# A change to a kernel

A Trainium2 kernel in Tile. Each change is traced through the code before it is run; then its result is given, and at the end why.

## The inputs

From the reference program:

~~~python
D_MODEL = 2048
BATCH = 1
SEQ = 512
DEPTH = 1
DEC_BATCH = 8
DEC_SEQ = 1
PAST_LEN = 4096
PAGE_SIZE = 128
MIX_WIDTH = D_MODEL
DN_WIDTH = MIX_WIDTH // 2
DN_HEADS = 8
DN_HEAD_DIM = DN_WIDTH // DN_HEADS
CONV_W = 4
CHUNK = 64
POOL_WIDTH = MIX_WIDTH - DN_WIDTH
POOL_WINDOWS = (2, 4, 8, 16)
N_POOL_GROUPS = len(POOL_WINDOWS)
POOL_GROUP = POOL_WIDTH // N_POOL_GROUPS
POOL_BUF = max(POOL_WINDOWS) - 1
D_FF = -(-8 * D_MODEL // (3 * 256)) * 256
IN_COLS = 4 * DN_WIDTH + 2 * DN_HEADS + POOL_WIDTH
EPS = 1e-6
kernel_name = "hymba_gdn_pool_decoder_step"
_drawn_inputs = setup_inputs
def setup_inputs(seed: int = 0) -> dict:
    key = jax.random.key(seed)
    ks = jax.random.split(key, 20)
    f32 = jnp.float32
    def nrm(k, shape, scale):
        return jax.random.normal(k, shape, f32) * scale
    x_prompt = nrm(ks[0], (BATCH, SEQ, D_MODEL), 1.0)
    x_sample = nrm(ks[1], (DEC_BATCH, DEC_SEQ, D_MODEL), 1.0)
    state_delta = nrm(ks[2], (DEPTH, DEC_BATCH, DN_HEADS, DN_HEAD_DIM, DN_HEAD_DIM), DN_HEAD_DIM ** -0.5)
    state_conv = nrm(ks[3], (DEPTH, DEC_BATCH, CONV_W - 1, 3 * DN_WIDTH), 1.0)
    state_pool = nrm(ks[4], (DEPTH, DEC_BATCH, POOL_BUF, POOL_WIDTH), 1.0)
    norm_mix = 1.0 + nrm(ks[5], (DEPTH, D_MODEL), 0.02)
    w_in = nrm(ks[6], (DEPTH, D_MODEL, IN_COLS), D_MODEL ** -0.5)
    conv_w = nrm(ks[7], (DEPTH, CONV_W, 3 * DN_WIDTH), CONV_W ** -0.5)
    a_log = jnp.log(jax.random.uniform(ks[8], (DEPTH, DN_HEADS), f32, 1.0, 16.0))
    dt = jnp.exp(jax.random.uniform(ks[9], (DEPTH, DN_HEADS), f32, math.log(1e-3), math.log(1e-1)))
    dt_bias = dt + jnp.log(-jnp.expm1(-dt))
    dn_norm = 1.0 + nrm(ks[10], (DEPTH, DN_HEAD_DIM), 0.02)
    w_pool = nrm(ks[11], (DEPTH, N_POOL_GROUPS, POOL_GROUP, POOL_GROUP), POOL_GROUP ** -0.5)
    pool_scale = 1.0 + nrm(ks[12], (DEPTH, POOL_WIDTH), 0.1)
    w_out = nrm(ks[13], (DEPTH, MIX_WIDTH, D_MODEL), (2 * DEPTH * MIX_WIDTH) ** -0.5)
    norm_ffn = 1.0 + nrm(ks[14], (DEPTH, D_MODEL), 0.02)
    w_gate_up = nrm(ks[15], (DEPTH, D_MODEL, 2 * D_FF), D_MODEL ** -0.5)
    w_down = nrm(ks[16], (DEPTH, D_FF, D_MODEL), (2 * DEPTH * D_FF) ** -0.5)
    norm_final = 1.0 + nrm(ks[17], (D_MODEL,), 0.02)
    return {"x_prompt": x_prompt, "x_sample": x_sample,
            "state_delta": state_delta, "state_conv": state_conv, "state_pool": state_pool,
            "norm_mix": norm_mix, "w_in": w_in, "conv_w": conv_w, "a_log": a_log,
            "dt_bias": dt_bias, "dn_norm": dn_norm, "w_pool": w_pool, "pool_scale": pool_scale,
            "w_out": w_out, "norm_ffn": norm_ffn, "w_gate_up": w_gate_up, "w_down": w_down,
            "norm_final": norm_final}
def setup_inputs(seed=0):
    import zlib
    import numpy as np
    out = dict(_drawn_inputs(seed))
    spreads = {}
    factors = {'dn_norm': 8.0, 'norm_ffn': 5.457, 'norm_final': 2.816}
    for name, (base, spread) in spreads.items():
        noise = np.random.default_rng([zlib.crc32(name.encode()), seed]).standard_normal(out[name].shape)
        drawn = base * np.exp(spread * noise) if base else spread * noise
        out[name] = __import__('jax').numpy.asarray(drawn.astype(out[name].dtype))
    for name, factor in factors.items():
        out[name] = (out[name] * factor).astype(out[name].dtype)
    return out
~~~

## The kernel

This version passes the check below. Parts that the changes do not touch are left out, as marked.

~~~python
from contextlib import ExitStack
import concourse.bass as bass
import concourse.tile as tile
from concourse import mybir
from concourse._compat import with_exitstack
from concourse.masks import make_identity
F32 = mybir.dt.float32
F32R = mybir.dt.float32r
I32 = mybir.dt.int32
AF = mybir.ActivationFunctionType
ALU = mybir.AluOpType
AX = mybir.AxisListType
PSUM = bass.MemoryType.PSUM
DRAM = bass.MemoryType.DRAM
P = 128
D = 2048
KT = D // P
NB = 8
SEQ = 512
NTOK = NB + SEQ
H = 8
NCH = 4
FF = 5632
FT = FF // P
EPS = 1e-6
POOLBUF = 15
CHUNKS = ((0, 264), (264, 520))
GROUPS = (11, 11, 11, 11)
HG = 8
BUFS = {
# ... lines 31 to 33 left out
SKEW = 3
AHEAD = 2000
@with_exitstack
def decoder_kernel(ctx, tc, x_prompt, x_sample, state_delta, state_conv, state_pool, norm_mix, w_in,
                   conv_w, a_log, dt_bias, dn_norm, w_pool, pool_scale, w_out, norm_ffn, w_gate_up,
                   w_down, norm_final, y_prompt, y_sample, nd_prompt, nc_prompt, np_prompt,
                   nd_sample, nc_sample, np_sample):
    nc = tc.nc
    te, act, dve, pool, sp = nc.tensor, nc.scalar, nc.vector, nc.gpsimd, nc.sync
    const = ctx.enter_context(tc.tile_pool(name="const", bufs=1))
    dram = ctx.enter_context(tc.tile_pool(name="dram", bufs=1, space=DRAM))
    ps_mm = ctx.enter_context(tc.tile_pool(name="ps_mm", bufs=3, space=PSUM))
    ps_dn = ctx.enter_context(tc.tile_pool(name="ps_dn", bufs=5, space=PSUM))
    wpl = ctx.enter_context(tc.tile_pool(name="wpl", bufs=3))
    big = ctx.enter_context(tc.tile_pool(name="big", bufs=1))
    def pst():
        return ps_dn.tile([P, 512], F32, tag="dn", name="dn")
    ident = const.tile([P, P], F32, name="ident")
    make_identity(nc, ident)
    ones = const.tile([P, P], F32, name="ones")
    pool.memset(ones, 1.0)
    triu = const.tile([P, P], F32, name="triu")
    pool.affine_select(out=triu, in_=ones, compare_op=ALU.is_ge, fill=0.0, base=0,
                       pattern=[[1, P]], channel_multiplier=-1)
    stril = const.tile([P, P], F32, name="stril")
    pool.affine_select(out=stril, in_=ones, compare_op=ALU.is_gt, fill=0.0, base=0,
                       pattern=[[-1, P]], channel_multiplier=1)
    mneg = const.tile([P, P], F32, name="mneg")
# ... lines 62 to 64 left out
    striu = const.tile([P, P], F32, name="striu")
    pool.affine_select(out=striu, in_=ones, compare_op=ALU.is_gt, fill=0.0, base=0,
                       pattern=[[1, P]], channel_multiplier=-1)
    i32 = const.tile([P, 32], F32, name="i32")
    s32 = const.tile([P, 32], F32, name="s32")
    for q in range(4):
        r = slice(32 * q, 32 * q + 32)
        pool.tensor_copy(i32[r, :], ident[r, r])
        pool.tensor_copy(s32[r, :], striu[r, r])
    mhalf = const.tile([P, 8], F32, name="mhalf")
    pool.memset(mhalf, -0.5)
    epst = const.tile([P, 1], F32, name="epst")
    pool.memset(epst, EPS)
    xh = big.tile([P, KT, NTOK], F32R, name="xh")
    xl = big.tile([P, KT, NTOK], F32R, name="xl")
    mixa = big.tile([P, 8, NTOK], F32, name="mixa")
    mixb = big.tile([P, 8, NTOK], F32, name="mixb")
    mix = [mixa[:, k, :] for k in range(8)] + [mixb[:, k, :] for k in range(8)]
    xhk = [xh[:, k, :] for k in range(KT)]
    xlk = [xl[:, k, :] for k in range(KT)]
    xs_d = dram.tile([KT, P, NTOK], F32, name="xs_d")
    def granule(view, k0, n, mcols):
        raw = wpl.tile([P, HG * P], F32, tag="raw", name="raw")
        hi = wpl.tile([P, HG * P], F32R, tag="hi", name="hi")
        lo = wpl.tile([P, HG * P], F32R, tag="lo", name="lo")
        f = n * mcols
        with tc.high_priority(offset=AHEAD):
            sp.dma_start(raw[:, :f].rearrange("p (k c) -> p k c", k=n), view[:, k0:k0 + n, :])
            act.copy(hi[:, :f], raw[:, :f])
            dve.tensor_tensor(lo[:, :f], raw[:, :f], hi[:, :f].bitcast(F32), op=ALU.subtract)
        return (hi[:, :f].rearrange("p (k c) -> p k c", k=n),
                lo[:, :f].rearrange("p (k c) -> p k c", k=n))
    def weights(view, K):
        ng = -(-K // HG)
        sizes = [K // ng + (1 if i < K % ng else 0) for i in range(ng)]
        out = []
        k0 = 0
        for n in sizes:
            hi, lo = granule(view, k0, n, P)
            for j in range(n):
                out.append((hi[:, j, :], lo[:, j, :]))
            k0 += n
        return out
    def product(w, hi, lo, evict, korder=None):
        K = len(w)
        ks = list(range(K)) if korder is None else korder
        acc = [ps_mm.tile([P, c1 - c0], F32, tag="mm", name="mm") for c0, c1 in CHUNKS]
        def step(ci, i):
            c0, c1 = CHUNKS[ci]
            k = ks[i]
            wh, wl = w[k]
            te.matmul(acc[ci], wh, hi[k][:, c0:c1], start=(i == 0), stop=False)
            te.matmul(acc[ci], wh, lo[k][:, c0:c1], start=False, stop=False)
            te.matmul(acc[ci], wl, hi[k][:, c0:c1], start=False, stop=(i == K - 1))
            if i == K - 1:
                with tc.high_priority(offset=AHEAD):
                    evict(ci, c0, c1, acc[ci])
        for i in range(K + SKEW):
            if i < K:
                step(0, i)
            if i >= SKEW:
                step(1, i - SKEW)
    def split(hi, lo, src):
        act.copy(hi, src)
        dve.tensor_tensor(lo, src, hi.bitcast(F32), op=ALU.subtract)
    def pow_mhalf(out, src):
        n = src.shape[0]
        pool.tensor_tensor(out, src, mhalf[:n, :src.shape[1]], op=ALU.pow)
    def rsqrt_wide(r, v, t):
        act.activation(t, v, AF.Sqrt)
        dve.reciprocal(r, t)
        dve.tensor_tensor(t, v, r, op=ALU.mult)
        dve.tensor_tensor(t, t, r, op=ALU.mult)
        dve.tensor_scalar(t, t, -0.5, 1.5, op0=ALU.mult, op1=ALU.add)
        dve.tensor_tensor(r, r, t, op=ALU.mult)
    def win_view(c0):
        return w_in[0].rearrange("(k p) c -> p k c", p=P)[:, :, c0:c0 + P]
    prm = const.tile([P, 160], F32, name="prm")
    with tc.tile_pool(name="ph0", bufs=2) as ph0:
        xts = []
        for ti in range(5):
            xt = ph0.tile([NB if ti == 0 else P, D], F32, name="xt", bufs=5)
            src = x_sample.rearrange("b s d -> (b s) d") if ti == 0 else x_prompt[0][P * (ti - 1):P * ti, :]
            sp.dma_start(xt, src)
            xts.append(xt)
        pr1 = ph0.tile([P, P], F32, name="pr1", bufs=1)
        pr2 = ph0.tile([32, P], F32, name="pr2", bufs=1)
        sp.dma_start(pr1[0:96, :], conv_w[0].rearrange("i (t p) -> (i t) p", p=P))
        sp.dma_start(pr1[96:112, :], norm_mix[0].rearrange("(t p) -> t p", p=P))
        sp.dma_start(pr1[112:128, :], norm_ffn[0].rearrange("(t p) -> t p", p=P))
        sp.dma_start(pr2[0:16, :], norm_final.rearrange("(t p) -> t p", p=P))
        sp.dma_start(pr2[16:24, :], pool_scale[0].rearrange("(t p) -> t p", p=P))
        sp.dma_start(pr2[24:25, :], dn_norm[0:1, :])
        ptp = pst()
        te.transpose(ptp[:, 0:128], pr1, ident)
        te.transpose(ptp[:, 128:153], pr2[:25, :], ident[:25, :25])
        dve.tensor_copy(prm[:, 0:153], ptp[:, 0:153])
        def cw(i, t):
            return prm[:, i * 24 + t:i * 24 + t + 1]
        def nmix(k):
            return prm[:, 96 + k:97 + k]
        def nffn(k):
            return prm[:, 112 + k:113 + k]
        def nfin(k):
            return prm[:, 128 + k:129 + k]
        def pscale(k):
            return prm[:, 144 + k:145 + k]
        dnw = prm[:, 152:153]
        ss0 = ph0.tile([P, 8], F32, name="ss0", bufs=1)
        rs0 = ph0.tile([P, 8], F32, name="rs0", bufs=1)
        rb = ph0.tile([P, NTOK], F32, name="rb", bufs=1)
        for ti in range(5):
            n, c0 = (NB, 0) if ti == 0 else (P, NB + P * (ti - 1))
            cs = slice(c0, c0 + n)
            xt = xts[ti]
            sq = ph0.tile([P, D], F32, name="sq", bufs=1)
            act.activation(sq[:n, :], xt[:n, :], AF.Square, accum_out=ss0[:n, ti:ti + 1])
            dve.tensor_scalar(ss0[:n, ti:ti + 1], ss0[:n, ti:ti + 1], 1.0 / D, EPS, op0=ALU.mult, op1=ALU.add)
            pow_mhalf(rs0[:n, ti:ti + 1], ss0[:n, ti:ti + 1])
            dg = ph0.tile([P, P], F32, name="dg")
            dve.tensor_scalar(dg[:n, :n], ident[:n, :n], rs0[:n, ti:ti + 1], None, op0=ALU.mult)
            pb = pst()
            te.matmul(pb[:, :n], ones[:n, :], dg[:n, :n], start=True, stop=True)
            dve.tensor_copy(rb[:, cs], pb[:, :n])
            for kg in range(4):
                pt = pst()
                ptv = pt[:, :4 * n].rearrange("p (k c) -> p k c", k=4)
                for kk in range(4):
                    k = 4 * kg + kk
                    te.transpose(ptv[:, kk, :], xt[:n, k * P:(k + 1) * P], ident[:n, :n])
                stg = ph0.tile([P, 512], F32, name="stg")
                sv = stg[:, :4 * n].rearrange("p (k c) -> p k c", k=4)
                act.copy(sv, ptv)
                sp.dma_start(xs_d[4 * kg:4 * kg + 4, :, cs].rearrange("k p c -> p k c"), sv)
                xm = ph0.tile([P, 512], F32, name="xm")
                xv = xm[:, :4 * n].rearrange("p (k c) -> p k c", k=4)
                for kk in range(4):
                    dve.scalar_tensor_tensor(xv[:, kk, :], ptv[:, kk, :], nmix(4 * kg + kk), rb[:, cs],
                                             op0=ALU.mult, op1=ALU.mult)
                hv = xh[:, 4 * kg:4 * kg + 4, cs]
                act.copy(hv, xv)
                (pool if kg % 2 else dve).tensor_tensor(xl[:, 4 * kg:4 * kg + 4, cs], xv, hv.bitcast(F32),
                                                        op=ALU.subtract)
    HB = H * NB
    u_d = dram.tile([HB, P], F32, name="u_d")
    kns = const.tile([P, H, NB], F32, name="kns")
    sgb = const.tile([P, 2, H, NB], F32, name="sgb")
    with ExitStack() as p1:
        gt = p1.enter_context(tc.tile_pool(name="gt", bufs=1))
        d1 = p1.enter_context(tc.tile_pool(name="d1", bufs=1))
        def d1tile(tag, shape, name, dtype=F32):
            return d1.tile(shape, dtype, tag=tag, name=name, bufs=BUFS[tag])
        def scratch(*tags):
            width = {"nb": 1024, "u": 1024}
            tiles = [[d1tile(t, [P, width.get(t, SEQ)], "sc_" + t), 0] for t in tags]
            def take(n):
                for x in tiles:
                    if x[1] + n <= x[0].shape[1]:
                        x[1] += n
                        return x[0][:, x[1] - n:x[1]]
                raise ValueError(n)
            return take
        gcs = gt.tile([P, NCH, H], F32, name="gcs")
        negc = gt.tile([P, NCH, H], F32, name="negc")
        edec = gt.tile([P, NCH, H], F32, name="edec")
        egl = gt.tile([P, NCH, H], F32, name="egl")
        btok = gt.tile([P, 5, H], F32, name="btok")
        gcr_d = dram.tile([H, SEQ], F32, name="gcr_d")
        def gates():
            take = scratch("aq", "g3")
            wba_raw = d1tile("s0", [P, KT, 16], "wba_raw")
            sp.dma_start(wba_raw, w_in[0].rearrange("(k p) c -> p k c", p=P)[:, :, 4096:4112])
            wba = d1tile("kd", [P, KT, 32], "wba", F32R)
            split(wba[:, :, 0:16], wba[:, :, 16:32], wba_raw)
            bas = d1tile("s0", [32, NTOK], "bas")
            for c0, c1 in CHUNKS:
                pa = ps_mm.tile([P, c1 - c0], F32, tag="mm", name="mm")
                for k in range(KT):
                    te.matmul(pa[:32, :], wba[:, k, :], xh[:, k, c0:c1], start=(k == 0), stop=False)
                    te.matmul(pa[:32, :], wba[:, k, :], xl[:, k, c0:c1], start=False, stop=(k == KT - 1))
                dve.tensor_copy(bas[:, c0:c1], pa[:32, :])
            pt = pst()
            for c in range(NCH):
                te.transpose(pt[:, 32 * c:32 * c + 32], bas[:, NB + P * c:NB + P * (c + 1)], ident[:32, :32])
            pt2 = pst()
            te.transpose(pt2[:NB, 0:32], bas[:, 0:NB], ident[:32, :32])
            bt2 = take(160).rearrange("p (c j) -> p c j", c=5)
            dve.memset(bt2[:, 4, :], 0.0)
            dve.tensor_copy(bt2[:, 0:4, :], pt[:, 0:128].rearrange("p (c j) -> p c j", c=4))
            dve.tensor_copy(bt2[:NB, 4, :], pt2[:NB, 0:32])
            bt = take(80).rearrange("p (c j) -> p c j", c=5)
# ... lines 256 to 260 left out
            eb = take(5 * H).rearrange("p (c h) -> p c h", c=5)
            dve.tensor_scalar(eb, bt[:, :, 0:8], -80.0, None, op0=ALU.max)
            act.activation(eb, eb, AF.Exp, scale=-1.0)
            dve.tensor_scalar(eb, eb, 1.0, None, op0=ALU.add)
# ... lines 265 to 315 left out
        scv = gt.tile([P, 24, NB], F32, name="scv")
        spv = gt.tile([P, NB, 8], F32, name="spv")
        ccs = gt.tile([P, NB, 24], F32, name="ccs")
        ccp = gt.tile([P, 3, 24], F32, name="ccp")
        pcs = gt.tile([P, NB, 8], F32, name="pcs")
        pcp = gt.tile([P, POOLBUF, 8], F32, name="pcp")
        kqs = gt.tile([P, H, NB, 2], F32, name="kqs")
        vsm = gt.tile([P, H, NB], F32, name="vsm")
        rcnt = gt.tile([P, 4, 16], F32, name="rcnt")
        def states():
            take = scratch("u", "nb")
            sct = take(576).rearrange("p (b i t) -> p b i t", b=NB, i=3)
            scf = sct.rearrange("p b i t -> p (b i t)")
            rows = state_conv[0].rearrange("b i (t p) -> (b i t) p", p=P)
            for j in range(5):
                n = min(P, 576 - P * j)
                nt = d1tile("R", [P, P], "nt")
                sp.dma_start(nt[:n, :], rows[P * j:P * j + n, :])
                pt = pst()
                te.transpose(pt[:, :n], nt[:n, :], ident[:n, :n])
                dve.tensor_copy(scf[:, P * j:P * j + n], pt[:, :n])
            tm = take(192).rearrange("p (t b) -> p t b", t=24)
            for i in range(3):
                wv = prm[:, i * 24:(i + 1) * 24].rearrange("p (t o) -> p t o", o=1).broadcast_to([P, 24, NB])
                sv = sct[:, :, i, :].rearrange("p b t -> p t b")
                if i == 0:
                    pool.tensor_tensor(scv, sv, wv, op=ALU.mult)
                else:
                    pool.tensor_tensor(tm, sv, wv, op=ALU.mult)
                    pool.tensor_tensor(scv, scv, tm, op=ALU.add)
            spt = take(960).rearrange("p (b j t) -> p b j t", b=NB, j=POOLBUF)
            spf = spt.rearrange("p b j t -> p (b j t)")
            rows = state_pool[0].rearrange("b j (t p) -> (b j t) p", p=P)
            for j in range(8):
                n = min(P, 960 - P * j)
                nt = d1tile("R", [P, P], "nt")
                sp.dma_start(nt[:n, :], rows[P * j:P * j + n, :])
                pt = pst()
                te.transpose(pt[:, :n], nt[:n, :], ident[:n, :n])
                dve.tensor_copy(spf[:, P * j:P * j + n], pt[:, :n])
            for gi in range(4):
                win = 2 << gi
                for t in (2 * gi, 2 * gi + 1):
                    dve.tensor_reduce(spv[:, :, t:t + 1],
                                      spt[:, :, 16 - win:15, t].rearrange("p b (j o) -> p b o j", o=1),
                                      axis=AX.X, op=ALU.add)
            it = d1tile("ys", [P, 16], "it", I32)
            pool.iota(it, pattern=[[1, 16]], base=1, channel_multiplier=0)
            itf = take(16)
            dve.tensor_copy(itf, it)
            dve.reciprocal(itf, itf)
            for gi in range(4):
                dve.tensor_scalar(rcnt[:, gi, :], itf, float(2 << gi), None, op0=ALU.mult)
            sp.dma_start(nc_sample[0, :, 0:2, :], state_conv[0, :, 1:3, :])
            sp.dma_start(np_sample[0, :, 0:14, :], state_pool[0, :, 1:15, :])
        utfs = []
        for i in range(2):
            ut = gt.tile([P, 2, NCH, P], F32, name=f"utf{i}")
            pool.memset(ut, 0.0)
            utfs.append(ut)
        sck = gt.tile([P, H, 3, NCH], F32, name="sck")
        nd_d = dram.tile([H, 4, NCH, 32, 32], F32, name="nd_d")
        ud_d = dram.tile([H, 4, 2, NCH, 32, 32], F32, name="ud_d")
        def v3(a):
            return a.rearrange("p (c j) -> p c j", c=NCH)
        def bc3(a):
            return a.rearrange("p (c o) -> p c o", o=1).broadcast_to([P, NCH, P])
        def ck(c):
            return slice(P * c, P * (c + 1))
        def qkv_tile(sec, h, out, between=None):
            t = sec * 8 + h
            w = weights(win_view(sec * 1024 + h * P), KT)
            ext = d1tile("ext", [P, 3 + SEQ], "ext")
            pool.memset(ext[:, 0:3], 0.0)
            def evict(ci, c0, c1, acc):
                if ci == 0:
                    act.copy(ext[:, 3:3 + 256], acc[:, NB:264])
                    dve.tensor_copy(ccs[:, :, t], acc[:, 0:NB])
                else:
                    act.copy(ext[:, 3 + 256:3 + 512], acc)
            product(w, xhk, xlk, evict)
            if between is not None:
                between()
            y = d1tile("y", [P, SEQ], "y")
            dve.tensor_scalar(y, ext[:, 0:SEQ], cw(0, t), None, op0=ALU.mult)
            for i in range(1, 4):
                dve.scalar_tensor_tensor(y, ext[:, i:i + SEQ], cw(i, t), y, op0=ALU.mult, op1=ALU.add)
            act.activation(out, y, AF.Silu)
            pool.tensor_copy(ccp[:, :, t], ext[:, SEQ:SEQ + 3])
            ys = d1tile("ys", [P, NB], "ys")
            dve.scalar_tensor_tensor(ys, ccs[:, :, t], cw(3, t), scv[:, t, :], op0=ALU.mult, op1=ALU.add)
            dst = vsm[:, h, :] if sec == 2 else kqs[:, h, :, 1 - sec]
            act.activation(dst, ys, AF.Silu)
        def decay(h):
            gcb = d1tile("g3", [P, SEQ], "gcb")
            sp.dma_start(gcb, gcr_d[h:h + 1, :].broadcast_to([P, SEQ]))
            dm = d1tile("g3", [P, SEQ], "dm")
            for c in range(NCH):
                dve.scalar_tensor_tensor(dm[:, ck(c)], gcb[:, ck(c)], gcs[:, c, h:h + 1], mneg,
                                         op0=ALU.subtract, op1=ALU.min)
            act.activation(dm, dm, AF.Exp)
            return gcb, dm
        def squares(src, ss):
            junk = d1tile("junk", [P, P], "junk")
            for c in range(NCH):
                act.activation(junk, src[:, ck(c)], AF.Square, accum_out=ss[:, c:c + 1])
        def keys(h, kT, nn, kd):
            _, dm = decay(h)
            ktp = pst()
            for c in range(NCH):
                te.transpose(ktp[:, ck(c)], kT[:, ck(c)], ident)
            ss = d1tile("ss", [P, NCH], "ss")
            squares(ktp, ss)
            dve.tensor_scalar(ss, ss, EPS, None, op0=ALU.add)
            rr = d1tile("rr", [P, NCH], "rr")
            pow_mhalf(rr, ss)
            fk, ik, ad = sck[:, h, 0, :], sck[:, h, 1, :], sck[:, h, 2, :]
            dve.tensor_tensor(fk, rr, rr, op=ALU.mult)
            dve.tensor_tensor(fk, fk, btok[:, 0:4, h], op=ALU.mult)
            dve.tensor_tensor(ik, ss, rr, op=ALU.mult)
            dve.tensor_tensor(ad, fk, edec[:, :, h], op=ALU.mult)
            gp_ = pst()
            for c in range(NCH):
                te.matmul(gp_[:, ck(c)], kT[:, ck(c)], kT[:, ck(c)], start=True, stop=True)
            for c in range(NCH):
                dve.scalar_tensor_tensor(nn[:, ck(c)], gp_[:, ck(c)], fk[:, c:c + 1], dm[:, ck(c)],
                                         op0=ALU.mult, op1=ALU.mult)
            dve.tensor_tensor(v3(kd), v3(ktp), bc3(ad), op=ALU.mult)
            nn3 = v3(nn)
            for q in range(4):
                r = slice(32 * q, 32 * q + 32)
                sp.dma_start(nd_d[h, q].rearrange("c s j -> s c j"), nn3[r, :, r])
            for q in range(4):
                r = slice(32 * q, 32 * q + 32)
                pool.memset(nn3[r, :, r], 0.0)
        def eliminate(b):
            hs = slice(4 * b, 4 * b + 4)
            nb = d1tile("nb", [64, 32, 32], "nb")
            sp.dma_start(nb.rearrange("p s j -> p (s j)"), nd_d[hs].rearrange("h q c s j -> (h q c) (s j)"))
            u = d1tile("u", [64, 32, 32], "u")
            uf = u.rearrange("p s j -> p (s j)")
            pool.memset(uf, 0.0)
            pool.memset(uf[:, 0:1024:33], 1.0)
            for t in range(31, 0, -1):
                w = 32 - t
                tm = d1tile("tm", [64, 256], "tm")
                tv = tm[:, 0:t * w].rearrange("p (s j) -> p s j", j=w)
                dve.tensor_tensor(tv, nb[:, 0:t, t:t + 1].broadcast_to([64, t, w]),
                                  u[:, t:t + 1, t:32].broadcast_to([64, t, w]), op=ALU.mult)
                dve.tensor_tensor(u[:, 0:t, t:32], u[:, 0:t, t:32], tv, op=ALU.subtract)
            sp.dma_start(ud_d[hs, :, 0].rearrange("h q c s j -> (h q) c (s j)"), uf)
            ut = d1tile("nb", [64, 32, 32], "ut")
            pool.tensor_copy(ut, u.rearrange("p s j -> p j s"))
            sp.dma_start(ud_d[hs, :, 1].rearrange("h q c s j -> (h q) c (s j)"), ut.rearrange("p s j -> p (s j)"))
        def delta(h, qT, kT, vT, nn, kd):
# ... lines 471 to 516 left out
            S = None
            for c in range(NCH):
                if S is None:
                    R = vs[:, ck(c)]
                else:
# ... lines 522 to 526 left out
                    R = Rt
                wp = pst()
                te.matmul(wp[:, 0:P], cur[:, ck(c)], R, start=True, stop=True)
                W = d1tile("W", [P, P], "W")
# ... lines 531 to 540 left out
                S = S2
# ... lines 542 to 576 left out
        def sample_product(h):
            pk = pst()
            for hf in range(2):
                s0 = d1tile("kd", [P, 4, P], "s0")
                sp.dma_start(s0, state_delta[0, 4 * hf:4 * hf + 4, h].rearrange("b k v -> k b v"))
                for j in range(4):
                    b = 4 * hf + j
                    te.matmul(pk[:, 2 * b:2 * b + 2], s0[:, j, :], kqs[:, h, b, :], start=True, stop=True)
            dve.tensor_copy(smp["kq"][:, 16 * h:16 * h + 16], pk[:, 0:16])
# ... lines 586 to 616 left out
        def conv_out():
            with tc.tile_pool(name="co", bufs=1) as co:
                for half in range(2):
                    pt = pst()
                    te.transpose(pt[:96, 0:P], ccs[:, 4 * half:4 * half + 4, :].rearrange("p b t -> p (b t)"), ident)
                    st = co.tile([96, P], F32, name="st", bufs=2)
# ... lines 623 to 628 left out
                st = co.tile([96, P], F32, name="st", bufs=2)
                dve.tensor_copy(st[:72, :], pt[:72, 0:P])
                sp.dma_start(nc_prompt[0, 0].rearrange("j (t p) -> (j t) p", p=P), st[:72, :])
        def z_tile(h):
            w = weights(win_view(3072 + h * P), KT)
            def evict(ci, c0, c1, acc):
                act.activation(mix[h][:, c0:c1], acc, AF.Silu)
            product(w, xhk, xlk, evict)
        wpv = w_pool[0].rearrange("g (k p) c -> p g k c", p=P)
        def pool_tile(t, dh, dl):
            gi = t // 2
            win = 2 << gi
            w = weights(win_view(4112 + t * P), KT)
            pe0 = d1tile("s0", [P, 528], "pe0")
            pool.memset(pe0[:, 0:15], 0.0)
            pw = d1tile("s2", [P, NTOK], "pw")
            def evict(ci, c0, c1, acc):
                if ci == 0:
                    act.copy(pe0[:, 15:15 + 256], acc[:, NB:264])
                    dve.tensor_copy(pcs[:, :, t], acc[:, 0:NB])
                else:
                    act.copy(pe0[:, 15 + 256:15 + 512], acc)
            product(w, xhk, xlk, evict)
            pool.tensor_copy(pcp[:, :, t], pe0[:, 512:527])
            cur = pe0
            d = 1
            while d < win:
                lo = 15 - (win - 2 * d)
                nxt = d1tile("g3", [P, 528], "pes")
                pool.tensor_tensor(nxt[:, lo:527], cur[:, lo:527], cur[:, lo - d:527 - d], op=ALU.add)
                cur = nxt
                d *= 2
            pool.tensor_tensor(cur[:, 15:15 + win - 1], cur[:, 15:15 + win - 1], rcnt[:, gi, 0:win - 1], op=ALU.mult)
            dve.scalar_tensor_tensor(pw[:, NB:NTOK], cur[:, 15:527], 1.0 / win, pe0[:, 15:527],
                                     op0=ALU.mult, op1=ALU.subtract)
            dve.tensor_tensor(pw[:, 0:NB], spv[:, :, t], pcs[:, :, t], op=ALU.add)
            dve.scalar_tensor_tensor(pw[:, 0:NB], pw[:, 0:NB], 1.0 / win, pcs[:, :, t],
                                     op0=ALU.mult, op1=ALU.subtract)
            split(dh[t % 2], dl[t % 2], pw)
        def pool_mix(gi, dh, dl):
            hi, lo = granule(wpv[:, gi], 0, 2, 256)
            for mo in range(2):
                w = [(hi[:, k, mo * P:(mo + 1) * P], lo[:, k, mo * P:(mo + 1) * P]) for k in range(2)]
                m = 8 + 2 * gi + mo
                def evict(ci, c0, c1, acc, m=m):
                    act.activation(mix[m][:, c0:c1], acc, AF.Copy, scale=pscale(m - 8))
                product(w, dh, dl, evict)
        def pool_out():
            with tc.tile_pool(name="po", bufs=1) as po:
                pt = pst()
                te.transpose(pt[:64, 0:P], pcs.rearrange("p b t -> p (b t)"), ident)
                st = po.tile([P, P], F32, name="st", bufs=2)
                dve.tensor_copy(st[:64, :], pt[:64, 0:P])
                for b in range(NB):
                    sp.dma_start(np_sample[0, b, 14, :].rearrange("(t p) -> t p", p=P), st[8 * b:8 * b + 8, :])
                pt = pst()
                te.transpose(pt[:120, 0:P], pcp.rearrange("p j t -> p (j t)"), ident)
                st = po.tile([P, P], F32, name="st", bufs=2)
                dve.tensor_copy(st[:120, :], pt[:120, 0:P])
                sp.dma_start(np_prompt[0, 0].rearrange("j (t p) -> (j t) p", p=P), st[:120, :])
        def first():
            gates()
            states()
        for b in range(2):
            hs = range(4 * b, 4 * b + 4)
            kds = {}
            for h in hs:
                kds[h] = d1tile("kd", [P, SEQ], "kd")
                kT, nn = mixb[:, h % 4, 0:SEQ], mixb[:, 4 + h % 4, 0:SEQ]
                qkv_tile(1, h, kT, between=first if h == 0 else None)
                keys(h, kT, nn, kds[h])
            eliminate(b)
            for h in hs:
                z_tile(h)
            for h in hs:
                kT, nn = mixb[:, h % 4, 0:SEQ], mixb[:, 4 + h % 4, 0:SEQ]
                qT = d1tile("s0", [P, SEQ], "qT")
                vT = d1tile("s2", [P, SEQ], "vT")
                qkv_tile(0, h, qT)
                qkv_tile(2, h, vT)
                delta(h, qT, kT, vT, nn, kds[h])
        conv_out()
        sample_norms()
# ... lines 712 to 723 left out
    f = ctx.enter_context(tc.tile_pool(name="f", bufs=2))
    sqa = const.tile([P, NTOK], F32, name="sqa")
    for k in range(KT):
        for c0, c1 in CHUNKS:
            split(xh[:, k, c0:c1], xl[:, k, c0:c1], mix[k][:, c0:c1])
    wov = w_out[0].rearrange("(k p) c -> p k c", p=P)
    def add_squares(m, c0, c1):
        sq = f.tile([P, 264], F32, tag="sq", name="sq")
        if m == 0:
            act.activation(sqa[:, c0:c1], mix[m][:, c0:c1], AF.Square)
        else:
            act.activation(sq[:, :c1 - c0], mix[m][:, c0:c1], AF.Square)
            dve.tensor_tensor(sqa[:, c0:c1], sqa[:, c0:c1], sq[:, :c1 - c0], op=ALU.add)
    def sample_state(h, hf):
        bs = slice(4 * hf, 4 * hf + 4)
        s0 = f.tile([P, 4, P], F32, tag="s0", name="s0")
        sp.dma_start(s0, state_delta[0, bs, h].rearrange("b k v -> k b v"))
        ub = f.tile([P, 4, P], F32, tag="ub", name="ub")
# ... lines 742 to 744 left out
        for j in range(4):
            b = 4 * hf + j
            dve.tensor_scalar(ub[:, j, :], ub[:, j, :], kns[:, h, b:b + 1], None, op0=ALU.mult)
            dve.scalar_tensor_tensor(ub[:, j, :], s0[:, j, :], sgb[:, 0, h, b:b + 1], ub[:, j, :],
                                     op0=ALU.mult, op1=ALU.add)
        sp.dma_start(nd_sample[0, bs, h].rearrange("b k v -> k b v"), ub)
    for m in range(KT):
        w = weights(wov[:, :, m * P:(m + 1) * P], KT)
        xr = f.tile([P, NTOK], F32, tag="xr", name="xr")
        sp.dma_start(xr, xs_d[m])
        def evict(ci, c0, c1, acc, m=m, xr=xr):
            dve.tensor_tensor(mix[m][:, c0:c1], acc, xr[:, c0:c1], op=ALU.add)
            add_squares(m, c0, c1)
        product(w, xhk, xlk, evict)
        sample_state(*divmod(m, 2))
    for c0, c1 in CHUNKS:
# ... lines 761 to 764 left out
    rb2 = f.tile([P, NTOK], F32, name="rb2", bufs=1)
    with tc.tile_pool(name="r2", bufs=1) as r2:
        v2 = r2.tile([P, NTOK], F32, name="v2")
        for c0, c1 in CHUNKS:
# ... lines 769 to 771 left out
        rsqrt_wide(rb2, v2, r2.tile([P, NTOK], F32, name="t2"))
    ap = ctx.enter_context(tc.tile_pool(name="ap", bufs=1))
    gmax = max(GROUPS)
    ah = ap.tile([P, gmax, NTOK], F32R, name="ah")
    al_ = ap.tile([P, gmax, NTOK], F32R, name="al_")
# ... lines 777 to 781 left out
    for gi, gn in enumerate(GROUPS):
        for j in range(gn):
            ft = f0 + j
            sg = f.tile([P, NTOK], F32, tag="sg", name="sg")
            w = weights(wgv[:, :, ft * P:(ft + 1) * P], KT)
            def evict(ci, c0, c1, acc, sg=sg):
                tt = f.tile([P, 264], F32, tag="tt", name="tt")[:, :c1 - c0]
                dve.tensor_tensor(tt, acc, rb2[:, c0:c1], op=ALU.mult)
                act.activation(sg[:, c0:c1], tt, AF.Silu)
                pool.tensor_tensor(sg[:, c0:c1], sg[:, c0:c1], rb2[:, c0:c1], op=ALU.mult)
            product(w, xhk, xlk, evict)
            w = weights(wgv[:, :, FF + ft * P:FF + (ft + 1) * P], KT)
            def evict(ci, c0, c1, acc, sg=sg, j=j):
                dve.tensor_tensor(sg[:, c0:c1], acc, sg[:, c0:c1], op=ALU.mult)
                split(ah[:, j, c0:c1], al_[:, j, c0:c1], sg[:, c0:c1])
            product(w, xhk, xlk, evict)
        last = gi == len(GROUPS) - 1
        for m in range(KT):
            w = weights(wdv[:, f0:f0 + gn, m * P:(m + 1) * P], gn)
            def evict(ci, c0, c1, acc, m=m, last=last):
                dve.tensor_tensor(mix[m][:, c0:c1], mix[m][:, c0:c1], acc, op=ALU.add)
                if last:
                    add_squares(m, c0, c1)
                    act.activation(mix[m][:, c0:c1], mix[m][:, c0:c1], AF.Copy, scale=nfin(m))
            product(w, ahk, alk, evict)
        f0 += gn
    for ti in range(5):
# ... lines 809 to 814 left out
        sv = f.tile([P, 1], F32, tag="sv", name="sv")
        rv = f.tile([P, 1], F32, tag="rv", name="rv")
        dve.tensor_scalar(sv[:n], pn[:n, 0:1], 1.0 / D, EPS, op0=ALU.mult, op1=ALU.add)
        pow_mhalf(rv[:n], sv[:n])
        for hf in range(2):
            ot = wpl.tile([P, HG * P], F32, tag="raw", name="raw")
# ... lines 821 to 830 left out
_INS = ['x_prompt', 'x_sample', 'state_delta', 'state_conv', 'state_pool', 'norm_mix', 'w_in', 'conv_w',
        'a_log', 'dt_bias', 'dn_norm', 'w_pool', 'pool_scale', 'w_out', 'norm_ffn', 'w_gate_up', 'w_down',
        'norm_final']
_OUTS = [((1, 512, 2048), 'float32'), ((8, 1, 2048), 'float32'), ((1, 1, 8, 128, 128), 'float32'),
         ((1, 1, 3, 3072), 'float32'), ((1, 1, 15, 1024), 'float32'), ((1, 8, 8, 128, 128), 'float32'),
         ((1, 8, 3, 3072), 'float32'), ((1, 8, 15, 1024), 'float32')]
def kernel(**inputs):
# ... lines 838 to 844 left out
    for name in _INS:
        a = _np.ascontiguousarray(inputs[name])
        arrays[f"in_{name}_dram"] = a
        args.append(nc.dram_tensor(f"in_{name}_dram", a.shape, _mybir.dt.from_np(a.dtype), kind="ExternalInput").ap())
    for i, (shape, dtype) in enumerate(_OUTS):
        dt = _mybir.dt.from_np(_np.dtype(dtype))
        args.append(nc.dram_tensor(f"out_{i}_dram", shape, dt, kind="ExternalOutput").ap())
# ... lines 852 to 856 left out
~~~

## The check

Each version is built for the chip and then run in the instruction-level simulator with its race detector on. The run must end, and the outputs must be finite and agree with the reference within bounds. A version can fail by a data race, a semaphore race, a deadlock, NaN or inf, wrong values, a read of memory that it has not written, or a refusal by the build. The simulator fills memory that was never written with NaN and refuses most reads of bytes that still belong to an earlier tile. Tile gives a tile its slot at its first write; tiles of one tag take their slots in the order in which the code first writes them, while other ready work may be reordered; a deadlock over slots is found when the kernel is built. The race detector takes semaphore waits and drains, with what follows from them, as order. Queue order serves between TensorE's matmuls and transposes, except in the row-tile case below; on another engine it does not order a compute instruction's write after an earlier compute instruction's read, whatever the distance. It also counts as data races, when nothing orders them, two engines on one PSUM bank and 32-partition quadrant, reads included; two matmuls from different row tiles of one tiling mode into one bank and quadrant; and two Pool instructions in which different Q7 cores both read or both write the same 16 partitions, the cores being counted from each operand's start partition. A wait on an engine's compute instruction covers its earlier compute instructions. Most reads of SBUF or PSUM bytes last written under another tensor's name are refused, padding included.

## Change 1, to the kernel above

~~~diff
--- before.py
+++ after.py
@@ -83,47 +83,57 @@
     xhk = [xh[:, k, :] for k in range(KT)]
     xlk = [xl[:, k, :] for k in range(KT)]
     xs_d = dram.tile([KT, P, NTOK], F32, name="xs_d")
-    def granule(view, k0, n, mcols):
+    def granule(view, k0, n, mcols, parts=None):
         raw = wpl.tile([P, HG * P], F32, tag="raw", name="raw")
         hi = wpl.tile([P, HG * P], F32R, tag="hi", name="hi")
         lo = wpl.tile([P, HG * P], F32R, tag="lo", name="lo")
         f = n * mcols
-        with tc.high_priority(offset=AHEAD):
+        def load():
             sp.dma_start(raw[:, :f].rearrange("p (k c) -> p k c", k=n), view[:, k0:k0 + n, :])
+        def cut():
             act.copy(hi[:, :f], raw[:, :f])
             dve.tensor_tensor(lo[:, :f], raw[:, :f], hi[:, :f].bitcast(F32), op=ALU.subtract)
+        if parts is None:
+            with tc.high_priority(offset=AHEAD):
+                load()
+                cut()
+        else:
+            parts.append((load, cut))
         return (hi[:, :f].rearrange("p (k c) -> p k c", k=n),
                 lo[:, :f].rearrange("p (k c) -> p k c", k=n))
-    def weights(view, K):
+    def weights(view, K, parts=None):
         ng = -(-K // HG)
         sizes = [K // ng + (1 if i < K % ng else 0) for i in range(ng)]
         out = []
         k0 = 0
         for n in sizes:
-            hi, lo = granule(view, k0, n, P)
+            hi, lo = granule(view, k0, n, P, parts)
             for j in range(n):
                 out.append((hi[:, j, :], lo[:, j, :]))
             k0 += n
         return out
-    def product(w, hi, lo, evict, korder=None):
+    def accumulators():
+        return [ps_mm.tile([P, c1 - c0], F32, tag="mm", name="mm") for c0, c1 in CHUNKS]
+    def step(acc, w, hi, lo, ci, k):
+        c0, c1 = CHUNKS[ci]
+        wh, wl = w[k]
+        te.matmul(acc[ci], wh, hi[k][:, c0:c1], start=(k == 0), stop=False)
+        te.matmul(acc[ci], wh, lo[k][:, c0:c1], start=False, stop=False)
+        te.matmul(acc[ci], wl, hi[k][:, c0:c1], start=False, stop=(k == len(w) - 1))
+    def product(w, hi, lo, evict):
         K = len(w)
-        ks = list(range(K)) if korder is None else korder
-        acc = [ps_mm.tile([P, c1 - c0], F32, tag="mm", name="mm") for c0, c1 in CHUNKS]
-        def step(ci, i):
-            c0, c1 = CHUNKS[ci]
-            k = ks[i]
-            wh, wl = w[k]
-            te.matmul(acc[ci], wh, hi[k][:, c0:c1], start=(i == 0), stop=False)
-            te.matmul(acc[ci], wh, lo[k][:, c0:c1], start=False, stop=False)
-            te.matmul(acc[ci], wl, hi[k][:, c0:c1], start=False, stop=(i == K - 1))
-            if i == K - 1:
-                with tc.high_priority(offset=AHEAD):
-                    evict(ci, c0, c1, acc[ci])
+        acc = accumulators()
+        def finish(ci):
+            with tc.high_priority(offset=AHEAD):
+                evict(ci, *CHUNKS[ci], acc[ci])
         for i in range(K + SKEW):
             if i < K:
-                step(0, i)
+                step(acc, w, hi, lo, 0, i)
+                if i == K - 1:
+                    finish(0)
             if i >= SKEW:
-                step(1, i - SKEW)
+                step(acc, w, hi, lo, 1, i - SKEW)
+        finish(1)
     def split(hi, lo, src):
         act.copy(hi, src)
         dve.tensor_tensor(lo, src, hi.bitcast(F32), op=ALU.subtract)
@@ -140,71 +150,122 @@
     def win_view(c0):
         return w_in[0].rearrange("(k p) c -> p k c", p=P)[:, :, c0:c0 + P]
     prm = const.tile([P, 160], F32, name="prm")
-    with tc.tile_pool(name="ph0", bufs=2) as ph0:
-        xts = []
-        for ti in range(5):
-            xt = ph0.tile([NB if ti == 0 else P, D], F32, name="xt", bufs=5)
-            src = x_sample.rearrange("b s d -> (b s) d") if ti == 0 else x_prompt[0][P * (ti - 1):P * ti, :]
-            sp.dma_start(xt, src)
-            xts.append(xt)
+    def cw(i, t):
+        return prm[:, i * 24 + t:i * 24 + t + 1]
+    def nmix(k):
+        return prm[:, 96 + k:97 + k]
+    def nffn(k):
+        return prm[:, 112 + k:113 + k]
+    def nfin(k):
+        return prm[:, 128 + k:129 + k]
+    def pscale(k):
+        return prm[:, 144 + k:145 + k]
+    dnw = prm[:, 152:153]
+    with tc.tile_pool(name="ph0", bufs=2) as ph0, tc.high_priority(offset=10 * AHEAD), tc.manual_schedule():
+        xts = {}
         pr1 = ph0.tile([P, P], F32, name="pr1", bufs=1)
         pr2 = ph0.tile([32, P], F32, name="pr2", bufs=1)
-        sp.dma_start(pr1[0:96, :], conv_w[0].rearrange("i (t p) -> (i t) p", p=P))
-        sp.dma_start(pr1[96:112, :], norm_mix[0].rearrange("(t p) -> t p", p=P))
-        sp.dma_start(pr1[112:128, :], norm_ffn[0].rearrange("(t p) -> t p", p=P))
-        sp.dma_start(pr2[0:16, :], norm_final.rearrange("(t p) -> t p", p=P))
-        sp.dma_start(pr2[16:24, :], pool_scale[0].rearrange("(t p) -> t p", p=P))
-        sp.dma_start(pr2[24:25, :], dn_norm[0:1, :])
-        ptp = pst()
-        te.transpose(ptp[:, 0:128], pr1, ident)
-        te.transpose(ptp[:, 128:153], pr2[:25, :], ident[:25, :25])
-        dve.tensor_copy(prm[:, 0:153], ptp[:, 0:153])
-        def cw(i, t):
-            return prm[:, i * 24 + t:i * 24 + t + 1]
-        def nmix(k):
-            return prm[:, 96 + k:97 + k]
-        def nffn(k):
-            return prm[:, 112 + k:113 + k]
-        def nfin(k):
-            return prm[:, 128 + k:129 + k]
-        def pscale(k):
-            return prm[:, 144 + k:145 + k]
-        dnw = prm[:, 152:153]
         ss0 = ph0.tile([P, 8], F32, name="ss0", bufs=1)
         rs0 = ph0.tile([P, 8], F32, name="rs0", bufs=1)
         rb = ph0.tile([P, NTOK], F32, name="rb", bufs=1)
-        for ti in range(5):
-            n, c0 = (NB, 0) if ti == 0 else (P, NB + P * (ti - 1))
-            cs = slice(c0, c0 + n)
-            xt = xts[ti]
-            sq = ph0.tile([P, D], F32, name="sq", bufs=1)
-            act.activation(sq[:n, :], xt[:n, :], AF.Square, accum_out=ss0[:n, ti:ti + 1])
+        span = {0: (0, NB), **{t: (NB + P * (t - 1), NB + P * t) for t in range(1, 5)}}
+        def load_x(ti):
+            xts[ti] = ph0.tile([NB if ti == 0 else P, D], F32, name="xt", bufs=5)
+            src = x_sample.rearrange("b s d -> (b s) d") if ti == 0 else x_prompt[0][P * (ti - 1):P * ti, :]
+            sp.dma_start(xts[ti], src)
+        def rstd(ti):
+            c0, c1 = span[ti]
+            n = c1 - c0
+            sq = ph0.tile([P, D], mybir.dt.bfloat16, name="sq", bufs=1)
+            act.activation(sq[:n, :], xts[ti], AF.Square, accum_out=ss0[:n, ti:ti + 1])
             dve.tensor_scalar(ss0[:n, ti:ti + 1], ss0[:n, ti:ti + 1], 1.0 / D, EPS, op0=ALU.mult, op1=ALU.add)
             pow_mhalf(rs0[:n, ti:ti + 1], ss0[:n, ti:ti + 1])
             dg = ph0.tile([P, P], F32, name="dg")
             dve.tensor_scalar(dg[:n, :n], ident[:n, :n], rs0[:n, ti:ti + 1], None, op0=ALU.mult)
             pb = pst()
             te.matmul(pb[:, :n], ones[:n, :], dg[:n, :n], start=True, stop=True)
-            dve.tensor_copy(rb[:, cs], pb[:, :n])
-            for kg in range(4):
-                pt = pst()
-                ptv = pt[:, :4 * n].rearrange("p (k c) -> p k c", k=4)
+            dve.tensor_copy(rb[:, c0:c1], pb[:, :n])
+        class Block:
+            def __init__(self, ti, kg):
+                self.ti, self.kg = ti, kg
+                self.c0, self.c1 = span[ti]
+                self.n = self.c1 - self.c0
+                self.ks = slice(4 * kg, 4 * kg + 4)
+            def turn(self):
+                self.pt = pst()
+                v = self.v3(self.pt)
                 for kk in range(4):
-                    k = 4 * kg + kk
-                    te.transpose(ptv[:, kk, :], xt[:n, k * P:(k + 1) * P], ident[:n, :n])
-                stg = ph0.tile([P, 512], F32, name="stg")
-                sv = stg[:, :4 * n].rearrange("p (k c) -> p k c", k=4)
-                act.copy(sv, ptv)
-                sp.dma_start(xs_d[4 * kg:4 * kg + 4, :, cs].rearrange("k p c -> p k c"), sv)
-                xm = ph0.tile([P, 512], F32, name="xm")
-                xv = xm[:, :4 * n].rearrange("p (k c) -> p k c", k=4)
+                    k = 4 * self.kg + kk
+                    te.transpose(v[:, kk, :], xts[self.ti][:, k * P:(k + 1) * P], ident[:self.n, :self.n])
+            def v3(self, t):
+                return t[:, :4 * self.n].rearrange("p (k c) -> p k c", k=4)
+            def fetch(self):
+                self.stg = self.v3(ph0.tile([P, 512], F32, name="stg", bufs=4))
+                act.copy(self.stg, self.v3(self.pt))
+                sp.dma_start(xs_d[self.ks, :, self.c0:self.c1].rearrange("k p c -> p k c"), self.stg)
+            def norm(self):
+                self.xm = self.v3(ph0.tile([P, 512], F32, name="xm", bufs=4))
                 for kk in range(4):
-                    dve.scalar_tensor_tensor(xv[:, kk, :], ptv[:, kk, :], nmix(4 * kg + kk), rb[:, cs],
-                                             op0=ALU.mult, op1=ALU.mult)
-                hv = xh[:, 4 * kg:4 * kg + 4, cs]
-                act.copy(hv, xv)
-                (pool if kg % 2 else dve).tensor_tensor(xl[:, 4 * kg:4 * kg + 4, cs], xv, hv.bitcast(F32),
-                                                        op=ALU.subtract)
+                    dve.scalar_tensor_tensor(self.xm[:, kk, :], self.stg[:, kk, :], nmix(4 * self.kg + kk),
+                                             rb[:, self.c0:self.c1], op0=ALU.mult, op1=ALU.mult)
+            def high(self):
+                act.copy(xh[:, self.ks, self.c0:self.c1], self.xm)
+            def low(self, eng):
+                eng.tensor_tensor(xl[:, self.ks, self.c0:self.c1], self.xm,
+                                  xh[:, self.ks, self.c0:self.c1].bitcast(F32), op=ALU.subtract)
+        load_x(1)
+        sp.dma_start(pr1[96:112, :], norm_mix[0].rearrange("(t p) -> t p", p=P))
+        sp.dma_start(pr1[112:128, :], norm_ffn[0].rearrange("(t p) -> t p", p=P))
+        sp.dma_start(pr1[0:96, :], conv_w[0].rearrange("i (t p) -> (i t) p", p=P))
+        load_x(2)
+        load_x(0)
+        load_x(3)
+        load_x(4)
+        parts = []
+        w_first = weights(win_view(1024), KT, parts)
+        for load, cut in parts:
+            load()
+        sp.dma_start(pr2[0:16, :], norm_final.rearrange("(t p) -> t p", p=P))
+        sp.dma_start(pr2[16:24, :], pool_scale[0].rearrange("(t p) -> t p", p=P))
+        sp.dma_start(pr2[24:25, :], dn_norm[0:1, :])
+        ptp = pst()
+        te.transpose(ptp[:, 0:128], pr1, ident)
+        dve.tensor_copy(prm[:, 0:128], ptp[:, 0:128])
+        blocks = [Block(ti, kg) for ti in (1, 0, 2) for kg in range(4)]
+        blocks += [Block(ti, kg) for kg in range(4) for ti in (3, 4)]
+        acc_first = accumulators()
+        n = len(blocks)
+        rstd(1)
+        for i in range(n + 3):
+            if i < n:
+                blocks[i].turn()
+                blocks[i].fetch()
+                if i == 1:
+                    rstd(2)
+                if i == 4:
+                    rstd(0)
+                if i == 6:
+                    rstd(3)
+                if i == 8:
+                    rstd(4)
+                blocks[i].norm()
+            if i == 8:
+                parts[0][1]()
+            if i == 11:
+                parts[1][1]()
+            if 1 <= i <= n:
+                blocks[i - 1].high()
+            if 2 <= i <= n + 1:
+                blocks[i - 2].low((dve, pool, pool)[i % 3])
+            if i >= 12 and i < 16:
+                for k in range(4 * (i - 12), 4 * (i - 11)):
+                    step(acc_first, w_first, xhk, xlk, 0, k)
+            if i >= 16 and i % 2 == 0:
+                for k in range(2 * (i - 16), 2 * (i - 14)):
+                    step(acc_first, w_first, xhk, xlk, 1, k)
+        ptq = pst()
+        te.transpose(ptq[:, 0:25], pr2[:25, :], ident[:25, :25])
+        dve.tensor_copy(prm[:, 128:153], ptq[:, 0:25])
     HB = H * NB
     u_d = dram.tile([HB, P], F32, name="u_d")
     kns = const.tile([P, H, NB], F32, name="kns")
@@ -382,9 +443,8 @@
             return a.rearrange("p (c o) -> p c o", o=1).broadcast_to([P, NCH, P])
         def ck(c):
             return slice(P * c, P * (c + 1))
-        def qkv_tile(sec, h, out, between=None):
+        def qkv_tile(sec, h, out, done=None):
             t = sec * 8 + h
-            w = weights(win_view(sec * 1024 + h * P), KT)
             ext = d1tile("ext", [P, 3 + SEQ], "ext")
             pool.memset(ext[:, 0:3], 0.0)
             def evict(ci, c0, c1, acc):
@@ -393,9 +453,12 @@
                     dve.tensor_copy(ccs[:, :, t], acc[:, 0:NB])
                 else:
                     act.copy(ext[:, 3 + 256:3 + 512], acc)
-            product(w, xhk, xlk, evict)
-            if between is not None:
-                between()
+            if done is None:
+                product(weights(win_view(sec * 1024 + h * P), KT), xhk, xlk, evict)
+            else:
+                for ci, (c0, c1) in enumerate(CHUNKS):
+                    evict(ci, c0, c1, done[ci])
+                states()
             y = d1tile("y", [P, SEQ], "y")
             dve.tensor_scalar(y, ext[:, 0:SEQ], cw(0, t), None, op0=ALU.mult)
             for i in range(1, 4):
@@ -686,16 +749,15 @@
                 st = po.tile([P, P], F32, name="st", bufs=2)
                 dve.tensor_copy(st[:120, :], pt[:120, 0:P])
                 sp.dma_start(np_prompt[0, 0].rearrange("j (t p) -> (j t) p", p=P), st[:120, :])
-        def first():
-            gates()
-            states()
         for b in range(2):
             hs = range(4 * b, 4 * b + 4)
             kds = {}
             for h in hs:
                 kds[h] = d1tile("kd", [P, SEQ], "kd")
                 kT, nn = mixb[:, h % 4, 0:SEQ], mixb[:, 4 + h % 4, 0:SEQ]
-                qkv_tile(1, h, kT, between=first if h == 0 else None)
+                qkv_tile(1, h, kT, done=acc_first if h == 0 else None)
+                if h == 0:
+                    gates()
                 keys(h, kT, nn, kds[h])
             eliminate(b)
             for h in hs:
~~~

### Trace

1. Hunks in order.
- `granule`/`weights`: optional `parts` list; tag `raw`/`hi`/`lo` (3 slots each) now may be loaded and cut at separate places.
- `accumulators`, `step`, `product`: `step` lifted out, `korder` gone, eviction moved to `finish`; tag `mm`, 3 PSUM banks.
- Phase 0: rewritten under `tc.manual_schedule()` as 20 `Block`s; tags `xt` (5), `sq` (now bf16), `dg` (2), `stg` and `xm` (4 each, were 2), `dn` banks (5); first product runs into `acc_first`; `prm` is written in two pieces.
- `qkv_tile`: `done` in place of `between`; `states()` called inside.
- Main loop: `first` removed, `gates()` after `qkv_tile(1, 0)`.

2. `product`, K=16. i=0..2 gives chunk 0 only; i=3 gives `step(...,0,3)` and `step(...,1,0)`; i=15 gives chunk 0 k=15, then `finish(0)`, then chunk 1 k=12; i=18 gives chunk 1 k=15, then `finish(1)`. For K=2 (`pool_mix`): i=0,1 run chunk 0, i=3,4 run chunk 1 with k=0,1. For K=11, i=13 runs chunk 1 k=10. `start=(k == 0)` and `stop=(k == len(w) - 1)` hold each time. Each accumulator has its own bank, so one group's start cannot clear another's written-bits. No printed caller passes `korder`.

3. Do the deferred closures capture the wrong granule? `load` and `cut` are defined inside each `granule` call, so `raw`, `hi`, `lo`, `f`, `n`, `k0` belong to that call. K=16 gives ng=2, sizes 8 and 8. `parts[0]` covers k 0..7, `parts[1]` k 8..15. Both loads are issued before the loop, cuts at i=8 and i=11. Two of three slots are taken; each granule's `hi` and `lo` are released after the last `acc_first` matmul that reads them. Views returned before the write are only names for slices; their first reads are at i=12.

4. Names. `Block` methods use `self.v3`, `self.n`, and the enclosing `xts`, `pst`, `ph0`, `rb`. The outer `n = len(blocks)` = 12 + 8 = 20 is not touched by `rstd`, whose `n` is local. The later outer `v3` does not enter a method call through `self`. `xts[0]` is [8, 2048], so `xts[self.ti][:, ...]` has 8 partitions against `ident[:8, :8]`.

5. `prm`. `pr1` rows 96..111, 112..127 and 0..95 are all loaded before `te.transpose(ptp[:, 0:128], pr1, ident)`. `nmix` reads columns 96..111, written by `prm[:, 0:128]`. Columns 128..152 come from `ptq`, whose `pr2` rows 0..24 are loaded. Their readers, `nfin`, `pscale` and `dnw`, come after phase 0 in the printed code. No unwritten read arises.

6. Is `rb` ready at each norm? Blocks 0-3 are ti 1, and `rstd(1)` precedes the loop. Blocks 4-7 are ti 0, with `rstd(0)` at i=4 before `blocks[i].norm()`. Blocks 8-11 are ti 2 (`rstd` at i=1). Blocks 12,14,16,18 are ti 3 (i=6), and 13,15,17,19 ti 4 (i=8). All in time.

7. Is `xh`/`xl` written before the matmuls read it? Block j has `high` at i=j+1 and `low` at i=j+2.
- Chunk 0, columns 0..263, needs ti 0, 1, 2. At i=12, k 0..3 needs blocks 0, 4, 8, the last low at i=10. At i=13 block 9 (i=11), at i=14 block 10 (i=12), at i=15 block 11 (i=13).
- Chunk 1, columns 264..519, needs ti 3 and 4. At i=16, `range(0, 4)` needs blocks 12, 13, low at i=14, 15. At i=18, `range(4, 8)` needs 15 at 17. At i=20, `range(8, 12)` needs 17 at 19. At i=22, `range(12, 16)` needs 19 at i=21.
`range(n + 3)` reaches 22, so k=15 with its stop is issued. `high` runs for blocks 0..19 and `low` for 0..19. Every tile is covered once.

8. Could slots form a cycle in a fixed order? `xm` of block j is last read by `low` at i=j+2; its slot is rewritten by `norm` at i=j+4. `stg` is read by the store and by `norm` at i=j, rewritten at j+4. `pt` is read only by `act.copy` in the same trip; `pb` is copied by DVE within `rstd`; `dn` has 5 banks. `dg` is read by a matmul in its own `rstd`. `sq` has one slot and is written only by ScalarE, with no reader. `xt` has 5 tiles for 5 slots. Every release stands earlier in the code than the write that needs it, so in-order queues make no cycle.

9. Operands. `norm` now reads `stg`, `prm`, `rb`, all fp32 SBUF from partition 0, legal on VectorE. `low` on `pool` reads `xm` and `xh` and writes `xl`, all SBUF, so the ban on PSUM for GpSimd is not met; each core stays in its own 16 partitions. The DVE reading `stg` rather than PSUM also removes the shared bank read with ScalarE. Does a bf16 `sq` spoil the statistic? `accum_out` goes to fp32 `ss0`; the Trainium skill's activation-table page says the accumulator sums the fp32 results along the free dimension. `sq` itself is never read.

10. Space while `ph0` is open, bytes per partition. `const`: six 512-byte masks 3072, `i32`+`s32` 256, `mhalf`+`epst` 64 padded, `prm` 640, `kns` 256, `sgb` 512, `sqa` 2080 = 6880. `wpl`: 9 × 4096 = 36864. `big`: 2 × 33280 + 2 × 16640 = 99840. `ph0`: `xt` 40960, `pr1`+`pr2` 1024, `ss0`+`rs0` 64, `rb` 2080, `sq` 4096, `dg` 1024, `stg` 8192, `xm` 8192 = 65632. Total 209216. The Trainium skill's SBUF page leaves about 208 KiB, so about 3,600 remain. Growth against the old version is 4096. Any unseen `const` tiles would have to exceed about 3,600 bytes; none printed do. PSUM stays at 3 + 5 = 8 banks.

11. `qkv_tile(1, 0, done=acc_first)`. `pool.memset(ext[:, 0:3])`, then `evict` for both chunks writes `ext[:, 3:515]` and `ccs[:, :, 8]`. `states()` then writes `scv` before `ys` reads `scv[:, t, :]`, and its `it` takes tag `ys` before `ys`, as earlier. `acc_first` holds two `mm` banks until these evictions, which precede `gates()`, the next `mm` user in the code. ScalarE and VectorE both read bank `acc[0]`; Tile serialises that pair.

12. Moving `gates()`. `keys` reads `edec`, `btok` and, through `decay`, `gcs` and `gcr_d`; the call stands before `keys`. `qkv_tile` reads none of these. `wba` in tag `kd` is first written in `gates`, and `kds[0]` first in `keys`, so its early `tile()` call takes no slot. `states` holds `u`, `nb`, `R`, `ys`; `gates` shows `aq`, `g3`, `s0`, `kd`, with nothing held across the two. Part of `gates` is left out and is not judged.

13. Reordering outside phase 0: `acc_first` evictions lack the old priority, which changes time only, since reads of `mm` still follow the last matmul by Tile's dependency.

14. Weighing. No fault was reached. The riskiest new access is the chunk 1 read of `xl` for k 12..15, closed by `blocks[i - 2].low(...)` at i=21 against the step at i=22. Remaining doubt lies in the margin of about 3,600 bytes and in the fixed-order section. The forecast is a pass.

Verdict before the run: it passes the check (chance of passing: 83 in 100).

### Result

The version passed the check.

## Why change 1 passed

A near version read memory that it had not written, or went out of bounds:

~~~text
RuntimeError: Attempt to read data for sbuf tensor scv_614 (id: 94) accessed memory that's potentially conflicting with
  - pr2_116 (line 167, id: 22)
~~~

From that version to this one:

~~~diff
--- before.py
+++ after.py
@@ -232,5 +232,5 @@
         te.transpose(ptp[:, 0:128], pr1, ident)
         dve.tensor_copy(prm[:, 0:128], ptp[:, 0:128])
-        blocks = [Block(ti, kg) for ti in (1, 2, 0) for kg in range(4)]
+        blocks = [Block(ti, kg) for ti in (1, 0, 2) for kg in range(4)]
         blocks += [Block(ti, kg) for kg in range(4) for ti in (3, 4)]
         acc_first = accumulators()
@@ -459,4 +459,5 @@
                 for ci, (c0, c1) in enumerate(CHUNKS):
                     evict(ci, c0, c1, done[ci])
+                states()
             y = d1tile("y", [P, SEQ], "y")
             dve.tensor_scalar(y, ext[:, 0:SEQ], cw(0, t), None, op0=ALU.mult)
@@ -758,5 +759,4 @@
                 if h == 0:
                     gates()
-                    states()
                 keys(h, kT, nn, kds[h])
             eliminate(b)
~~~

The easiest place to break was the key path of head 0. `qkv_tile(1, 0, ...)` now runs without `between=first`, yet near its end it still runs `dve.scalar_tensor_tensor(ys, ccs[:, :, t], cw(3, t), scv[:, t, :], ...)`. The only printed writer of `scv` is `states()`: the mult into `scv` at i=0 and the adds at i=1 and 2. The tile has no value until then. Here `states()` stands in the `else` branch, after the two `evict` calls and before `ys`, so the write precedes the read in code order and Tile orders the pair.

The near version called `states()` after `qkv_tile` had returned, behind `gates()`. The `scv` read for `ys` then came first in the code, and Tile could not tie it to a later writer. The other differing line, the order of `blocks`, touches neither `scv` nor the place of `states()`. The message names a read of tensor `scv` whose bytes conflict with `pr2`, a tile of the closed `ph0` pool, which fits a first read with no write before it. The message does not name the reading instruction; the `ys` line is likely, being the first printed read. The deciding rule is the check's: most reads of bytes last written under another tensor's name are refused. The writer order comes from the code.

`gates()` may stay after the call, because no line of `qkv_tile` reads its outputs, while `keys` does.

The trace in hindsight. The forecast was right. Step 11 decided it: it names `states()` writing `scv` before `ys` reads it, the very order the near version lacked. Step 12 closes the companion move of `gates()`. Recounted: `ph0` 65632 and the whole 209216 bytes against about 208 KiB, with growth 4096; last `low` at i=21 before the step at i=22. The result settles the two doubts of step 14, the space margin and slots under the fixed order, as far as build and simulator go; no chip run was made. Step 12 rests partly on the left-out body of `gates`, and step 5 on left-out readers of `dnw`.

To carry over. When a setup call is moved out of a callback or past a helper, list each tile it writes and find the first read of each inside that helper; the call must stand before that read in the code, since Tile cannot order a read after a write that is traced later.
